# A change to a kernel

A Trainium2 kernel in raw Bass. Each change is traced through the code before it is run; then its result is given, and at the end why.

## The inputs

From the reference program:

~~~python
D_MODEL = 1024
BATCH = 1
SEQ = 256
DEPTH = 2
N_A = DEPTH // 2
N_B = DEPTH - N_A
GLA_HEADS = 4
GLA_QK = D_MODEL // 2
GLA_V = D_MODEL
GLA_HEAD_K = GLA_QK // GLA_HEADS
GLA_HEAD_V = GLA_V // GLA_HEADS
GATE_RANK = 16
GATE_TAU = 16.0
GLA_CHUNK = 64
GLA_IN = 2 * GLA_QK + 2 * GLA_V + GATE_RANK
SB_HEADS = 16
SB_HEAD_DIM = D_MODEL // SB_HEADS
BLOCK_Q = 128
D_FF = 4 * D_MODEL
DEEPNORM_ALPHA = (2.0 * DEPTH) ** 0.25
DEEPNORM_BETA = (8.0 * DEPTH) ** -0.25
LN_EPS = 1e-5
RMS_EPS = 1e-6
HEAD_DIM = 64
N_FOX_HEADS = D_MODEL // (2 * HEAD_DIM)
N_RET_HEADS = D_MODEL // (2 * HEAD_DIM)
FOX_WIDTH = N_FOX_HEADS * HEAD_DIM
RET_WIDTH = N_RET_HEADS * HEAD_DIM
MIX_WIDTH = FOX_WIDTH + RET_WIDTH
D_FF_2 = -(-8 * D_MODEL // (3 * 128)) * 128
CONV_WIDTH = 3
PLE_DIM = 256
Q_BLOCK = 128
RET_CHUNK = 128
ROPE_BASE = 10000.0
NORM_EPS = 1e-6
GN_EPS = 1e-5
IN_SIZES = (FOX_WIDTH, FOX_WIDTH, FOX_WIDTH, N_FOX_HEADS, RET_WIDTH, RET_WIDTH, RET_WIDTH, RET_WIDTH)
def setup_inputs(seed=0):
    out = dict(first_inputs(seed))
    for name, value in second_inputs(seed + 1).items():
        if name != "x":
            out[name + "_2"] = value
    return out
def setup_inputs(seed=0):
    import zlib
    import numpy as np
    out = dict(_drawn_inputs(seed))
    spreads = {}
    factors = {'gla_b_a': 4.48,
     'gla_norm_g': 8.0,
     'forget_bias_2': 25.52,
     'conv_b_2': 8.0,
     'ple_norm_w_2': 5.037}
    for name, (base, spread) in spreads.items():
        noise = np.random.default_rng([zlib.crc32(name.encode()), seed]).standard_normal(out[name].shape)
        drawn = base * np.exp(spread * noise) if base else spread * noise
        out[name] = __import__('jax').numpy.asarray(drawn.astype(out[name].dtype))
    for name, factor in factors.items():
        out[name] = (out[name] * factor).astype(out[name].dtype)
    return out
~~~

## The kernel

This version passes the check below. Parts that the changes do not touch are left out, as marked.

~~~python
import concourse.bass as bass
from concourse import mybir
from contextlib import ExitStack
import numpy as np
S = 256
D = 1024
NT = D // 128
FF = 4096
FF2 = 2816
DEPTH = 2
CW = 2048
N_UP = FF // 256
# ... lines 13 to 17 left out
GLA_H, SB_H, FOX_H, RET_H = 4, 16, 8, 8
# ... lines 19 to 41 left out
CONST = dict(ident=0, ones=128, blk=384, tri=512, neg=640, perm=768, scan=896, mask=1152, cos=1536, sin=1792, eps=2048, fold=2050)
NCONST = 2058
def build_program(nc, xT, xtok, lnp, wstream, wa1, wa2, wf, fbias, pT, params, consts, decay, out):
# ... lines 45 to 47 left out
    with ctx:
        def sb(name, shape, dt=f32):
            return ctx.enter_context(nc.sbuf_tensor(name, shape, dt))
        def sem(name):
            return ctx.enter_context(nc.semaphore(name))
        raw = sb("raw", [128, RAW, CW])
        whi = sb("whi", [128, SPLIT, CW], f32r)
        wlo = sb("wlo", [128, SPLIT, CW], f32r)
        hT = sb("hT", [128, NT, S])
        xs = sb("xs", [128, NT, 2, S], f32r)
        xhi, xlo = xs[:, :, 0, :], xs[:, :, 1, :]
        y = sb("y", [128, NT, S])
        sq = sb("sq", [128, NT, S])
        qT = sb("qT", [128, NT, S])
        kT = sb("kT", [128, NT, S])
        v = sb("v", [128, 2, D])
        gT = sb("gT", [128, NT, S])
        hhi = sb("hhi", [128, 3, 2, S], f32r)
        hlo = sb("hlo", [128, 3, 2, S], f32r)
        misc = sb("misc", [128, 3072])
        cst = sb("cst", [128, NCONST])
        pv = sb("pv", [128, NPV])
        wf_sb = sb("wf_sb", [128, DEPTH, NT, 32])
        wa1_sb = wf_sb[:, 0, :, :]
        fb_sb = sb("fb_sb", [FOX_H, DEPTH])
        low_rank = sb("low_rank", [128, 3, S])
        a1_sb, cum = low_rank[:, 0, :], low_rank[0:FOX_H, :, :]
        r_col = sb("r_col", [128, 2])
        ln_st = sb("ln_st", [128, 2, 5])
        stat = sb("stat", [128, 4, 8])
        pick = hhi[0:104, 0:2, :, :].rearrange("p a b (c m) -> p (a b c) m", m=128)
        cum_hl = hlo[0:104, 0, 0, :]
        def const(name, n):
            return cst[:, CONST[name]:CONST[name] + n]
        def par(name, i):
            return pv[:, PV[name] + i:PV[name] + i + 1]
        ident, blk, tri, neg, perm = (const(n, 128) for n in ("ident", "blk", "tri", "neg", "perm"))
# ... lines 85 to 90 stand in the diff
        yf, sqf, qf, kf, gf, hf = (flat(t) for t in (y, sq, qT, kT, gT, hT))
        wa2_sb = sqf[:, 1536:2048]
        rs = misc[:, 2048:3072]
        rs1 = misc[:, 2048:2304]
        dec = misc[:, 0:2048].rearrange("p (h s) -> p h s", h=RET_H)
        def wide(ap, n):
            return ap.unsqueeze(1).to_broadcast([ap.shape[0], n, ap.shape[1]])
        def pair(t, j):
            return t[:, 2 * j:2 * j + 2, :]
        def two(ap):
            return ap.rearrange("p (t s) -> p t s", t=2)
        acc = ctx.enter_context(nc.psum_tensor("acc", [128, NT, S], f32))
        ring = ctx.enter_context(nc.psum_tensor("ring", [128, 4, 512], f32))
        def bank(i):
# ... lines 105 to 109 left out
        raw_in = [sem(f"raw_in{i}") for i in range(RAW)]
        hi_made, lo_made = sem("hi_made"), sem("lo_made")
        chunk_used = sem("chunk_used")
        gemm_free = sem("gemm_free")
        const_in, wa1_in, par_in, dec_in, p_in = (sem(n) for n in ("const_in", "wa1_in", "par_in", "dec_in", "p_in"))
        x_in = [sem(f"x_in{q}") for q in range(4)]
        piece_in = [sem(f"piece_in{q}") for q in range(3)] + [raw_in[0]]
        piece_hi, piece_lo = sem("piece_hi"), sem("piece_lo")
        out_made, out_in = sem("out_made"), sem("out_in")
        acc_zero, acc_done, out_done = sem("acc_zero"), sem("acc_done"), sem("out_done")
        xh_made, x_made, h_made = sem("xh_made"), sem("x_made"), sem("h_made")
        y_made, mean_done, yc_made = sem("y_made"), sem("mean_done"), sem("yc_made")
        sq_made, var_done, rs_made = (sem(n) for n in ("sq_made", "var_done", "rs_made"))
        hid_cross, hid_sq, hid_hi, hid_lo = (sem(n) for n in ("hid_cross", "hid_sq", "hid_hi", "hid_lo"))
        a_cross, a_sum, g_cross, g_sum = (sem(n) for n in ("a_cross", "a_sum", "g_cross", "g_sum"))
        a_copied, conv_step, conv_made, gelu_made = (sem(n) for n in ("a_copied", "conv_step", "conv_made", "gelu_made"))
        prod_made, prod_hi, prod_lo = sem("prod_made"), sem("prod_hi"), sem("prod_lo")
        p_hi, p_lo, sig_made = sem("p_hi"), sem("p_lo"), sem("sig_made")
        wf_made, r_col_done, r_col_copied = sem("wf_made"), sem("r_col_done"), sem("r_col_copied")
        silu_made, sq_summed = sem("silu_made"), sem("sq_summed")
        z_scaled, gelu_scaled = sem("z_scaled"), sem("gelu_scaled")
        pick_made = sem("pick_made")
        proj_done = sem("proj_done")
        xt_in, gb_in = sem("xt_in"), sem("gb_in")
        ln_acc, ln_mean, ln_rs, ln_h, ln_T, ln_w = (sem("ln_" + n) for n in ("acc", "mean", "rs", "h", "T", "w"))
        dve_own, act_own, pool_own = sem("dve_own"), sem("act_own"), sem("pool_own")
        (a1_done, a1_copied, gate_done, g_ln, g_cum, g_exp, g_kend, g_dec, g_attd, g_attc, g_attm, g_ktd, g_ktc,
# ... lines 137 to 143 stand in the diff
            sem("fox_" + n) for n in ("log", "logit", "lnf", "cum", "z", "mx", "e", "p", "td", "tc", "o"))
        r_rot, r_rdy, r_s, r_m, r_o, r_c, r_mean, r_yc, r_sq, r_var, r_rs = (
            sem("ret_" + n) for n in ("rot", "rdy", "s", "m", "o", "c", "mean", "yc", "sq", "var", "rs"))
        def tok(t, half):
            return slice(t * D + half * 512, t * D + half * 512 + 512)
        def ln_bank(n, t, half):
            return acc_bank(2 * t + half) if n % 2 else bank(2 * t + half)
        def turn_bank(n, t, half):
            return bank(2 * t + half) if n % 2 else acc_bank(2 * t + half)
        def four(ap):
            return ap.rearrange("p (f s) -> p f s", f=4)
        def h_weighted(t, half):
            return four(kf[:, tok(t, half)])
# ... lines 157 to 160 left out
        def sb_bank(h):
            return acc_bank(2 + h % 2) if h // 2 % 3 == 0 else bank((h - 2) % 6)
# ... lines 163 to 171 left out
            def sync(self, ins):
                self.need(self.mark(ins))
        block = ctx.enter_context(nc.Block())
        @block.sync
        def _(sp):
            for q in range(4):
                sp.dma_start(pair(hT, q), xT[:, 2 * q:2 * q + 2, :]).then_inc(x_in[q], 16)
                sp.dma_start(raw[:, 0, piece(q)], wstream[0][:, piece(q)]).then_inc(piece_in[q], 16)
            for c in range(1, RAW):
                sp.dma_start(raw[:, c, :], wstream[c]).then_inc(raw_in[c], 16)
            with sp.Fori(1, N_CHUNKS // RAW) as m:
                for j in range(RAW):
                    sp.wait_ge(lo_made, m * RAW + (j + 1 - RAW))
                    sp.dma_start(raw[:, j, :], wstream[m * RAW + j]).then_inc(raw_in[j], 16)
            for c in range(N_CHUNKS // RAW * RAW, N_CHUNKS):
                sp.wait_ge(lo_made, c + 1 - RAW)
                sp.dma_start(raw[:, c % RAW, :], wstream[c]).then_inc(raw_in[c % RAW], 16)
            for j in range(4):
                sp.wait_ge(out_made, j + 1)
                sp.dma_start(out[:, 2 * j:2 * j + 2, :], pair(y, j)).then_inc(out_in, 16)
            sp.wait_ge(out_in, 4 * 16)
# ... lines 193 to 203 left out
        def split_lo(dve, c, m=0, per=RAW):
# ... lines 205 to 209 left out
            dve.tensor_tensor(wlo[:, c % SPLIT, :], raw[:, c % RAW, :], whi[:, c % SPLIT, :].bitcast(f32),
                              ALU.subtract).then_inc(lo_made, 1)
        @block.tensor
        def _(pe):
# ... lines 214 to 217 left out
            def gemm(c, b, x_need=None, tokens_out=False, m=0, turned=False):
# ... lines 219 to 221 left out
                if x_need is not None:
                    for k in range(NT):
# ... lines 224 to 227 left out
                        for t in range(2):
                            w = slice(k * 256 + t * 128, k * 256 + t * 128 + 128)
                            mm = three(outs[t], wh[:, w], wl[:, w], xhi[:, k, :], xlo[:, k, :], k == 0 and t == 0,
                                       k == NT - 1, skip_group_check=True)
# ... lines 232 to 242 left out
            def first_gemm():
                for q in range(4):
                    pe.wait_ge(*((piece_lo, q + 1) if q < 3 else (lo_made, 1)))
                    pe.wait_ge(x_made, q + 1)
                    for k in (2 * q, 2 * q + 1):
                        for t in range(2):
                            w = slice(k * 256 + t * 128, k * 256 + t * 128 + 128)
                            mm = three(bank(0)[:, t * 256:t * 256 + 256], whi[:, 0, w], wlo[:, 0, w], xhi[:, k, :],
                                       xlo[:, k, :], k == 0 and t == 0, k == NT - 1, skip_group_check=True)
                mm.then_inc(chunk_used, 1)
            def wide_gemm(c, b, x_need=None, mc=0, between=None):
# ... lines 254 to 257 left out
                for k, t in order:
# ... lines 259 to 263 left out
                    pe.matmul(bank(b + t)[:, 0:256], wl[:, w], xhi[:, k, :], start=k == 0, stop=False,
                              skip_group_check=True)
                    mm = pe.matmul(bank(b + t), wh[:, w], xs[:, k, :, :].rearrange("p a s -> p (a s)"), start=False,
                                   stop=k == NT - 1, skip_group_check=True)
                mm.then_inc(chunk_used, 1)
            def rows_gemm_half(c, X, t):
# ... lines 270 to 273 left out
                for k in range(NT):
# ... lines 275 to 277 left out
                    mm = three(bank(0)[:, t * 256:t * 256 + 256], xhi[:, k, at], xlo[:, k, at], wh[:, w], wl[:, w],
                               t == 0 and k == 0, k == NT - 1, skip_group_check=True)
                if t == 1:
                    mm.then_inc(chunk_used, 1)
            def wide_half(c, X, t):
# ... lines 283 to 286 left out
                for k in range(NT):
                    if k % 4 == 0:
                        pe.wait_ge(x_made, 4 * X + 2 * t + k // 4 + 1)
                    for f in range(2):
                        w, o = slice(k * 256 + f * 128, k * 256 + f * 128 + 128), two(bank(f))
                        pe.matmul(o[:, 0, at], wl[:, w], xhi[:, k, at], start=t == 0 and k == 0, stop=False,
                                  skip_group_check=True)
                        mm = pe.matmul(o[:, :, at], wh[:, w], xs[:, k, :, at], start=False, stop=k == NT - 1,
                                       skip_group_check=True)
                if t == 1:
                    mm.then_inc(chunk_used, 1)
            def rows_half(n, c, t, half, l1, l2, first, last, ks=range(2)):
                o, wh, wl = ln_bank(n, t, half), whi[:, c % SPLIT, :], wlo[:, c % SPLIT, :]
                for k in range(2):
                    w = slice(k * D + half * 512, k * D + half * 512 + 512)
                    at = slice(t * 128, t * 128 + 128)
                    pe.matmul(o, l1[:, k, at], wh[:, w], start=first and k == 0, stop=False, skip_group_check=True)
                    pe.matmul(o, l1[:, k, at], wl[:, w], start=False, stop=False, skip_group_check=True)
                    mm = pe.matmul(o, l2[:, k, at], wh[:, w], start=False, stop=last and k == 1, skip_group_check=True)
                return mm
            def busy(o, n):
                for _ in range(n):
                    pe.matmul(o, ident, cosT, start=True, stop=True, skip_group_check=True)
# ... lines 310 to 355 left out
            def down(c, s, mc=0, last=False):
                pe.wait_ge(lo_made, mc + (c + 1))
                for k in range(2):
                    for t in range(NT):
                        w = slice(k * D + t * 128, k * D + t * 128 + 128)
                        mm = three(acc[:, t, :], whi[:, c % SPLIT, w], wlo[:, c % SPLIT, w], hhi[:, s, k, :],
                                   hlo[:, s, k, :], False, False, skip_group_check=True)
# ... lines 363 to 374 left out
            def ple_projection(c, L):
                pe.wait_ge(lo_made, c + 1)
                pe.wait_ge(p_lo, L + 1)
                for j in range(4):
                    pe.wait_ge(y_made, 4 * (2 + 3 * L) + j + 1)
                    for k in range(2):
                        for t in (2 * j, 2 * j + 1):
                            w = slice(k * D + t * 128, k * D + t * 128 + 128)
                            mm = three(acc[:, t, :], whi[:, c % SPLIT, w], wlo[:, c % SPLIT, w], hhi[:, 2, k, :],
                                       hlo[:, 2, k, :], k == 0 and t % 2 == 0, k == 1, skip_group_check=True)
                    mm.then_inc(*((proj_done, 1) if j < 3 else (chunk_used, 1)))
            def product_by_rows(c0, X, before_high, after_first):
                for j in range(4):
# ... lines 388 to 390 left out
                    for half in range(2):
                        if j == 0 and half and before_high is not None:
                            pe.wait_ge(*before_high)
                        for k in range(2):
                            for t in range(4 * half, 4 * half + 4):
                                w = slice(k * D + t * 128, k * D + t * 128 + 128)
                                mm = three(bank(t // 2)[:, (t % 2) * 256:(t % 2) * 256 + 256], whi[:, c % SPLIT, w],
                                           wlo[:, c % SPLIT, w], xhi[:, 2 * j + k, :], xlo[:, 2 * j + k, :],
                                           j == 0 and k == 0 and t % 2 == 0, j == 3 and k == 1, skip_group_check=True)
# ... lines 400 to 418 left out
            def mlp(n, x_need, last_src, early):
                c0, free, h0, m1 = C_MLP[n], FREE[f"mlp{n}"], N_UP * n, 2 * n + 1
                def hid(i):
                    return hhi[:, i % 3, :, :], hlo[:, i % 3, :, :]
# ... lines 423 to 469 left out
            def score_pair(b0, b1, t, l, r):
                even, odd = slice(0, 64), slice(64, 128)
                pe.matmul(b0[:, 0:256], l[even, t, 0:128], r[even, t, :], start=True, stop=False, skip_group_check=True)
                pe.matmul(b1[:, 0:256], l[odd, t, 0:128], r[odd, t, :], start=True, stop=False, skip_group_check=True)
                m0 = pe.matmul(b0[:, 256:384], l[even, t, 128:256], r[even, t, 128:256], start=False, stop=False,
                               skip_group_check=True)
                m1 = pe.matmul(b1[:, 256:384], l[odd, t, 128:256], r[odd, t, 128:256], start=False, stop=False,
                               skip_group_check=True)
                return m0, m1
            def value_pair(t, col, W0, W1):
                o0, o1 = acc[0:64, t, :], acc[64:128, t, :]
                pe.matmul(o0, v[:, 0, col:col + 64], W0[:, 0:256], start=True, stop=False, skip_group_check=True)
                pe.matmul(o1, v[:, 0, col + 64:col + 128], W1[:, 0:256], start=True, stop=False, skip_group_check=True)
                pe.matmul(o0[:, 128:256], v[:, 1, col:col + 64], W0[:, 256:384], start=False, stop=True,
                          skip_group_check=True)
                return pe.matmul(o1[:, 128:256], v[:, 1, col + 64:col + 128], W1[:, 256:384], start=False, stop=True,
                                 skip_group_check=True)
            def by_fours(w):
                for k in range(NT):
                    mm = pe.matmul(acc[32 * (k % 4):32 * (k % 4) + 32, 0, :], w[:, k, :], hT[:, k, :], start=k < 4,
                                   stop=k >= 4, skip_group_check=True, tile_position=(0, 32 * (k % 4)))
# ... lines 491 to 494 left out
            def gate_logits():
                pe.wait_ge(a1_copied, 1)
                pe.wait_ge(par_in, 3 * 16)
                for h in range(GLA_H):
                    mm = pe.matmul(acc[:, 2 + h, :], wa2_sb[:, h * 128:h * 128 + 128], a1_sb,
                                   start=(h % 2 == 0), stop=True, skip_group_check=True)
# ... lines 501 to 516 left out
            keT = two(yf[:, 0:1024])
# ... lines 518 to 537 left out
            def output(h):
                for e in range(2):
                    ec = h * 256 + e * 128
                    for t in range(2):
                        pe.matmul(acc[:, 2 * h + e, t * 128:t * 128 + 128], v[:, t, ec:ec + 128],
                                  attm[:, t, h * 128:h * 128 + 128], start=True, stop=False, skip_group_check=True)
                        for n in (2 * t, 2 * t + 1):
                            if n:
                                sc = (n - 1) * 1024 + ec
                                mm = pe.matmul(acc[:, 2 * h + e, n * 64:n * 64 + 64], misc[:, sc:sc + 128],
                                               qT[:, h, n * 64:n * 64 + 64], start=False, stop=True,
                                               skip_group_check=True)
# ... lines 550 to 568 left out
            pe.wait_ge(gemm_free, FREE["gla_in"] + 12)
            variance(1)
            output(2)
            output(3)
            variance(2)
            variance(3)
            rows_product(0, C_GLA_O, 1, lambda: pe.wait_ge(g_rs, GLA_H), (0, 1), lambda: wide_half(C_MLP[0], 2, 0))
            mlp(0, 2, hf, lambda: rows_gemm_half(C_SB_IN, 3, 0))
            def sb_scores(p):
                if p >= 3:
                    pe.wait_ge(s_w, 2 * p - 4)
                else:
                    pe.wait_ge(gemm_free, FREE["sb_in"] + (9, 10, 12)[p])
                m0, m1 = score_pair(sb_bank(2 * p), sb_bank(2 * p + 1), p, kT, qT)
# ... lines 583 to 592 stand in the diff
                    pe.wait_ge(x_made, 4 * 4 + p // 2 - 1)
                pe.wait_ge(s_wm, 2 * p + 2)
                W0, W1 = (sqf[:, (h % 4) * 384:(h % 4) * 384 + 384] for h in (2 * p, 2 * p + 1))
                value_pair(p % 4, p * 128, W0, W1).then_inc(s_o, 2)
            def sb_second():
                sb_scores(1)
# ... lines 599 to 610 stand in the diff
                sb_values(p - 1)
                sb_sums(2 * p + 1)
            def last_values():
                sb_values(SB_H // 2 - 1)
                pe.wait_ge(s_w, SB_H)
            pe.wait_ge(s_w, SB_H - 4)
            rows_product(2, C_SB_O, 4, last_values, (1, 0), lambda: wide_half(C_MLP[1], 5, 0))
            mlp(1, 5, yf, None)
            for L in range(DEPTH):
                X = 6 + 4 * L
                def forget_logits():
                    if L == 0:
                        pe.wait_ge(wf_made, 1)
                    pe.wait_ge(y_made, 4 * 3 * L + 4)
                    by_fours(wf_sb[:, L, :, :]).then_inc(f_part, 1)
                def forget_fold():
                    pe.wait_ge(f_copied, L + 1)
                    pe.matmul(acc[0:FOX_H, 1, :], fold, a1_sb, start=True, stop=True,
                              skip_group_check=True).then_inc(f_log, 1)
                def scale_column():
                    pe.wait_ge(rs_made, 3 * L + 1)
                    for t in range(2):
                        mm = pe.matmul(acc[:, 4, t:t + 1], rs1[:, t * 128:t * 128 + 128], ident[:, 0:1],
                                       start=(t == 0), stop=True, skip_group_check=True)
                    mm.then_inc(r_col_done, 1)
                def rotate(n):
# ... lines 637 to 641 left out
                    for t in range(4, NT):
                        mm = pe.matmul(acc[:, t, :], perm, (kT if n else qT)[:, t, :], start=(t % 2 == 0),
                                       stop=True, skip_group_check=True)
                    mm.then_inc(r_rot, 1)
                def fox_scores(p):
# ... lines 647 to 652 left out
                    for part in range(4):
                        for h in (2 * p, 2 * p + 1):
                            b, r = bank(2 + h % 2), slice(64 * (h % 2), 64 * (h % 2) + 40)
                            q, k = qT[head(h), p, :], kT[head(h), p, :]
                            if part == 0:
                                pe.matmul(b[:, 0:128], q[:, 0:128], k[:, 0:128], start=True, stop=False,
                                          skip_group_check=True)
                            elif part == 1:
                                pe.matmul(b[:, 128:384], q[:, 128:256], k, start=False, stop=False,
                                          skip_group_check=True)
                            elif part == 2:
                                pe.matmul(b[:, 0:128], pick[r, h, :], cum_hl[r, 0:128], start=False, stop=False,
                                          skip_group_check=True)
                            else:
                                pe.matmul(b[:, 128:384], pick[r, h, :], cum_hl[r, :], start=False, stop=True,
                                          skip_group_check=True).then_inc(f_z, 1)
# ... lines 669 to 714 left out
                for j in range(2):
                    pe.wait_ge(r_c, 2 * L + j + 1)
                    pe.matmul(acc_bank(2 + j), blk, yf[:, 1024 + j * 512:1536 + j * 512], start=True,
# ... lines 718 to 734 left out
        def _(act):
# ... lines 736 to 753 left out
            def layer_norm(n, X, last=False):
                def scale(t):
                    act.wait_ge(ln_mean, 2 * n + t + 1)
                    st = ln_st[:, t, :]
                    own.sync(act.activation(gf[:, 0:1024], yf[:, t * D:t * D + D], ACT.Square, bias=st[:, 2:3],
# ... lines 759 to 761 left out
                def high(t, half):
# ... lines 763 to 769 left out
                for half in range(2):
                    high(0, half)
# ... lines 772 to 775 left out
                for half in range(2):
                    high(1, half)
# ... lines 778 to 806 left out
            def mlp(n):
# ... lines 808 to 811 left out
                def high(i, m=0):
                    s = i % 3
                    act.wait_ge(hid_sq, m * 6 + (h0 + i + 1))
                    act.copy(hhi[:, s, :, :], pair(qT, s)).then_inc(hid_hi, 1)
                def step(i, m=0):
# ... lines 817 to 819 left out
                    high(i, m)
# ... lines 821 to 823 left out
                high(0)
# ... lines 825 to 830 left out
            def ffn(L):
# ... lines 832 to 837 left out
                def a_crossed(c, i, m=0):
                    act.wait_ge(chunk_used, m * RAW + (c + 1))
                    act.copy(two(yf[:, 0:512]), cross_half(0)).then_inc(a_cross, 1)
                def g_crossed(c, i, m=0):
                    act.wait_ge(chunk_used, m * RAW + (c + 1))
                    act.copy(two(yf[:, 512:1024]), cross_half(2)).then_inc(g_cross, 1)
                def high(i, m=0):
                    s = i % 2
                    act.wait_ge(prod_made, m * 2 + (b + i + 1))
                    act.copy(hhi[:, s, :, :], two(gf[:, s * 512:s * 512 + 512])).then_inc(prod_hi, 1)
# ... lines 848 to 853 left out
                high(0)
                with act.Fori(0, (N_FF - 1) // 2) as m:
                    for i in range(1, 3):
# ... lines 857 to 863 left out
                        high(i, m)
# ... lines 865 to 876 left out
            act.dma_start(cst[:, :], consts).then_inc(const_in, 16)
# ... lines 878 to 892 left out
            def gate_exp():
                act.wait_ge(g_cum, 2)
                act.activation(yf[:, 0:1024], yf[:, 0:1024], ACT.Exp, scale=1 / 16).then_inc(g_exp, 1)
                act.activation(sqf[:, 0:1024], yf[:, 1024:2048], ACT.Exp, scale=1 / 16).then_inc(g_exp, 1)
                act.activation(sqf[:, 1024:2048], yf[:, 1024:2048], ACT.Exp, scale=-1 / 16).then_inc(g_exp, 1)
# ... lines 898 to 903 left out
            def keys_copied():
                act.wait_ge(g_ktd, 1)
                own.mark(act.copy(yf[:, 0:512], acc_bank(0)))
                act.copy(yf[:, 512:1024], acc_bank(1)).then_inc(g_ktc, 1)
# ... lines 908 to 952 left out
            def sb_logs(h):
                a = gf[:, (h % 5) * 384:(h % 5) * 384 + 384]
                act.wait_ge(s_abs, h + 1)
                own.sync(act.activation(a, a, ACT.Exp, scale=-1.0))
                act.activation(a, a, ACT.Ln, bias=1.0).then_inc(s_ln, 1)
            def sb_weights(h):
                act.wait_ge(s_lw, h + 1)
                if h >= 4:
                    act.wait_ge(s_o, h - 3)
                act.activation(sqf[:, (h % 4) * 384:(h % 4) * 384 + 384], sb_bank(h)[:, 0:384],
                               ACT.Exp).then_inc(s_w, 1)
            def sb_out_high(j):
                act.wait_ge(s_o, 4 * j + 4)
                act.copy(pair(xhi, j), pair(acc, j % 2)).then_inc(xh_made, 1)
            def sb_first():
                sb_logs(0)
                sb_logs(1)
            def sb_second():
                sb_logs(2)
                sb_logs(3)
# ... lines 973 to 985 stand in the diff
            layer_norm(2, 5)
            split_hi(act, C_SB_O + 3 + AHEAD)
            act.wait_ge(ln_h, 12)
            load_gb(3)
            mlp(1)
            layer_norm(3, 6, last=True)
            split_hi(act, C_MLP[1] + 2 * N_UP - 1 + AHEAD)
            for L in range(DEPTH):
                X = 6 + 4 * L
                if L:
                    act.wait_ge(p_lo, L)
                act.dma_start(two(gf[:, 1024:1536]), pT[L]).then_inc(p_in, 16)
                squares_of_h(3 * L)
# ... lines 999 to 1006 left out
                def p_high():
                    act.wait_ge(p_in, 16 * (L + 1))
                    act.copy(hhi[:, 2, :, :], two(gf[:, 1024:1536])).then_inc(p_hi, 1)
# ... lines 1010 to 1015 left out
                def v_evacuate(j, part):
# ... lines 1017 to 1019 left out
                    dest, b = v_part(part), bank(in_bank(j))
# ... lines 1021 to 1092 left out
        def _(dve):
            own = Own(dve, dve_own)
            def x_low(X, src, js=range(4)):
                for j in js:
                    dve.wait_ge(xh_made, 4 * X + j + 1)
                    dve.tensor_tensor(pair(xlo, j), src(j), pair(xhi, j).bitcast(f32), ALU.subtract).then_inc(x_made, 1)
# ... lines 1099 to 1104 left out
            def layer_norm(n, X, last=False):
                dest = yf if last else hf
                def residual(t, half):
# ... lines 1108 to 1111 left out
                    return own.mark(dve.scalar_tensor_tensor(yf[:, tok(t, half)], hf[:, tok(t, half)], ALPHA,
                                                             ln_bank(n, t, half), ALU.mult, ALU.add,
                                                             accum_out=ln_st[:, t, half:half + 1]))
                def centre(t):
                    st = ln_st[:, t, :]
                    dve.tensor_scalar(st[:, 2:3], st[:, 0:1], st[:, 1:2], -1 / D, ALU.add, ALU.mult).then_inc(ln_mean, 1)
                    dve.wait_ge(ln_mean, 2 * n + t + 1)
                    return [own.mark(dve.scalar_tensor_tensor(hf[:, tok(t, half)], yf[:, tok(t, half)], st[:, 2:3],
                                                              sqf[:, half * 512:half * 512 + 512], ALU.add, ALU.mult))
                            for half in range(2)]
                def normed(t, half, centred):
# ... lines 1123 to 1125 left out
                    dve.scalar_tensor_tensor(dest[:, tok(t, half)], hf[:, tok(t, half)], ln_st[:, t, 4:5],
                                             sqf[:, D + half * 512:D + half * 512 + 512], ALU.mult,
                                             ALU.add).then_inc(ln_h, 1)
# ... lines 1129 to 1133 left out
                def low(t, halves=range(2)):
                    for half in halves:
                        dve.wait_ge(xh_made, 4 * X + 2 * t + half + 1)
                        dve.tensor_tensor(x_part(xlo, t, half),
                                          h_weighted(t, half) if last else four(turn_bank(n, t, half)),
                                          x_part(xhi, t, half).bitcast(f32), ALU.subtract).then_inc(x_made, 1)
# ... lines 1140 to 1151 left out
                else:
                    low(0)
# ... lines 1154 to 1157 left out
                if not last:
                    low(1)
                    return
                weighted(1, 0)
                low(0, [0])
                weighted(1, 1)
                low(1, [0])
                low(0, [1])
                low(1, [1])
            def weighted_low(X, w, i0, js=range(4)):
                for j in js:
                    dve.wait_ge(xh_made, 4 * X + j + 1)
                    for t in (2 * j, 2 * j + 1):
                        ins = dve.scalar_tensor_tensor(xlo[:, t, :], hT[:, t, :], par(w, i0 + t),
                                                       xhi[:, t, :].bitcast(f32), ALU.mult, ALU.subtract)
                    ins.then_inc(x_made, 1)
            def sum_squares(n):
                dve.wait_ge(sq_made, 4 * n + 4)
                own.sync(dve.tensor_tensor(sq[:, 0:4, :], sq[:, 0:4, :], sq[:, 4:8, :], ALU.add))
                own.sync(dve.tensor_tensor(sq[:, 0:2, :], sq[:, 0:2, :], sq[:, 2:4, :], ALU.add))
                dve.tensor_tensor(sq[:, 0, :], sq[:, 0, :], sq[:, 1, :], ALU.add).then_inc(sq_summed, 1)
# ... lines 1179 to 1184 left out
            def mlp(n):
                c0, free, h0 = C_MLP[n], FREE[f"mlp{n}"], N_UP * n
                def hidden(i, m=0):
                    s = i % 3
                    dve.wait_ge(hid_cross, m * 6 + (h0 + i + 1))
                    dve.tensor_tensor(pair(kT, s), main_half(2 * (i % 2)), pair(qT, s), ALU.add).then_inc(gemm_free, 1)
# ... lines 1191 to 1195 left out
                    dve.tensor_tensor(hlo[:, s, :, :], pair(qT, s), hhi[:, s, :, :].bitcast(f32),
                                      ALU.subtract).then_inc(hid_lo, 1)
# ... lines 1198 to 1220 left out
            def ffn(L):
# ... lines 1222 to 1224 left out
                def a_part(c, i, m=0):
                    s = i % 2
                    at, half = yf[:, 1024:1536], yf[:, 0:512]
                    dve.wait_ge(a_cross, m * 2 + (b + i + 1))
                    dve.tensor_tensor(two(at), main_half(0), two(half), ALU.add).then_inc(a_sum, 1)
# ... lines 1230 to 1232 left out
                def conv(i, m=0):
                    s = i % 2
                    dve.wait_ge(a_copied, m * 2 + (b + i + 1))
                    for step in range(3):
                        for t in range(2):
# ... lines 1238 to 1241 left out
                            if step == 0:
                                bias = pv[:, bass.ds(tile + (PV["conv_b"] + L * FT), 1)]
                                ins = dve.tensor_scalar(o, qf[:, at:at + 256], w, bias, ALU.mult, ALU.add)
                            else:
                                ins = dve.scalar_tensor_tensor(o, qf[:, at:at + 256], w, o, ALU.mult, ALU.add)
# ... lines 1247 to 1249 left out
                def g_total(i, m=0):
                    dve.wait_ge(g_cross, m * 2 + (b + i + 1))
                    dve.tensor_tensor(two(yf[:, 1536:2048]), main_half(2), two(yf[:, 512:1024]), ALU.add).then_inc(g_sum, 1)
                def gated(c, i, m=0):
# ... lines 1254 to 1261 left out
                    dve.tensor_tensor(gf[:, s * 512:s * 512 + 512], kf[:, 1024 + s * 512:1536 + s * 512],
                                      yf[:, 1536:2048], ALU.mult).then_inc(prod_made, 1)
                def low(i, m=0):
# ... lines 1265 to 1267 left out
                    dve.tensor_tensor(hlo[:, s, :, :], two(gf[:, s * 512:s * 512 + 512]), hhi[:, s, :, :].bitcast(f32),
                                      ALU.subtract).then_inc(prod_lo, 1)
# ... lines 1270 to 1277 left out
                low(0)
                with dve.Fori(0, (N_FF - 1) // 2) as m:
                    for i in range(1, 3):
# ... lines 1281 to 1287 left out
                        low(i, m)
                split_lo(dve, c0 + 3 * N_FF - 1 + AHEAD)
            for q in range(4):
                x_low(0, lambda j: pair(hT, j), [q])
                dve.wait_ge(*((piece_hi, q + 1) if q < 3 else (hi_made, 1)))
                dve.tensor_tensor(wlo[:, 0, piece(q)], raw[:, 0, piece(q)], whi[:, 0, piece(q)].bitcast(f32),
                                  ALU.subtract).then_inc(piece_lo if q < 3 else lo_made, 1)
            for c in range(1, AHEAD + 3):
                split_lo(dve, c)
            b4 = yf[:, 1024:2048]
            dve.wait_ge(g_ln, 1)
            dve.wait_ge(par_in, 3 * 16)
            dve.wait_ge(const_in, 16)
            for h in range(GLA_H):
                n = own.mark(dve.tensor_scalar(yf[:, h * 256:h * 256 + 256], acc[:, 2 + h, :], par("b_a", h), 0.0,
                                               ALU.add, ALU.min))
            own.need(n)
            own.sync(dve.tensor_tensor(yf[:, 0:1024], yf[:, 0:1024], sqf[:, 0:1024], ALU.subtract))
            for h in range(GLA_H):
                s = slice(h * 256, h * 256 + 256)
                last = dve.tensor_tensor_scan(b4[:, s], scanm, yf[:, s], 0.0, ALU.mult, ALU.add)
# ... lines 1309 to 1311 left out
            dve.tensor_tensor(yf[:, 0:1024].rearrange("p (a c) -> p a c", c=64), b3[:, :, 63:64].to_broadcast([128, 16, 64]),
                              b3, ALU.subtract).then_inc(g_cum, 1)
# ... lines 1314 to 1331 left out
            for n in range(3):
                dve.wait_ge(g_ud, max(n + 1, 2))
                for h in range(GLA_H):
# ... lines 1335 to 1338 left out
                    else:
                        d = sqf[:, h * 256 + n * 64 + 63:h * 256 + n * 64 + 64]
                        ins = dve.scalar_tensor_tensor(misc[:, at:at + 256], misc[:, at - 1024:at - 768], d, u,
                                                       ALU.mult, ALU.add)
# ... lines 1343 to 1363 left out
            dve.wait_ge(x_made, 8)
            layer_norm(0, 2)
            split_lo(dve, C_GLA_O + 3 + AHEAD)
            mlp(0)
            layer_norm(1, 3)
            split_lo(dve, C_MLP[0] + 2 * N_UP - 1 + AHEAD)
            def sb_abs(h):
                s = (h % 5) * 384
                dve.wait_ge(s_z, h + 1)
                if h >= 5:
                    dve.wait_ge(s_sp, h - 4)
                z = sb_bank(h)[:, 0:384]
                dve.tensor_scalar(gf[:, s:s + 384].bitcast(i32), z.bitcast(i32), 0x7FFFFFFF, None,
                                  ALU.bitwise_and).then_inc(s_abs, 1)
# ... lines 1378 to 1413 stand in the diff
            for j in range(3):
                split_lo(dve, C_SB_O + j + AHEAD)
            layer_norm(2, 5)
            split_lo(dve, C_SB_O + 3 + AHEAD)
            mlp(1)
            layer_norm(3, 6, last=True)
            split_lo(dve, C_MLP[1] + 2 * N_UP - 1 + AHEAD)
            def add_to_h(j, psum):
                dve.tensor_tensor(pair(hT, j), pair(hT, j), psum, ALU.add).then_inc(y_made, 1)
            for L in range(DEPTH):
                X = 6 + 4 * L
                sum_squares(3 * L)
                split_lo(dve, C_IN[L] + AHEAD)
# ... lines 1427 to 1440 left out
                own.sync(dve.tensor_scalar(cum[:, 1, :], cum[:, 1, :], fb_sb[:, L:L + 1], 0.0, ALU.add, ALU.min))
                own.sync(dve.tensor_tensor(cum[:, 1, :], cum[:, 1, :], cum[:, 0, :], ALU.subtract))
                own.sync(dve.tensor_tensor_scan(cum[:, 2, :], cst[0:FOX_H, CONST["ones"]:CONST["ones"] + S], cum[:, 1, :],
                                                0.0, ALU.mult, ALU.add))
# ... lines 1445 to 1448 left out
                for a in (0, 64):
                    ins = dve.scalar_tensor_tensor(cum_hl[a + 32:a + 32 + FOX_H, :], cum[:, 2, :], -1.0,
                                                   cum_hl[0:FOX_H, :].bitcast(f32), ALU.mult, ALU.subtract)
# ... lines 1452 to 1457 left out
                def rotary(n):
# ... lines 1459 to 1462 left out
                    dve.tensor_tensor(t, t, turned, ALU.add).then_inc(r_rdy, 1)
                for j in range(4, 14):
# ... lines 1465 to 1471 left out
                    if j < 12 and j % 2 == 0:
                        for h in (j - 4, j - 3):
# ... lines 1474 to 1477 left out
                            own.mark(dve.tensor_tensor_reduce(P[:, 0:128], b[:, 0:128], maskadd[:, 0:128], 1.0, -3.0e38,
                                                              ALU.add, ALU.max, st[:, 0:1]))
                            own.sync(dve.tensor_tensor_reduce(P[:, 128:384], b[:, 128:384], maskadd[:, 128:384], 1.0,
                                                              -3.0e38, ALU.add, ALU.max, st[:, 1:2]))
# ... lines 1482 to 1493 left out
                    if j == 9:
                        dve.wait_ge(p_hi, L + 1)
                        dve.tensor_tensor(hlo[:, 2, :, :], two(gf[:, 1024:1536]), hhi[:, 2, :, :].bitcast(f32),
                                          ALU.subtract).then_inc(p_lo, 1)
# ... lines 1498 to 1509 left out
                for j in range(2):
                    dve.wait_ge(r_mean, 2 * L + j + 1)
                    dve.scalar_tensor_tensor(pair(y, 2 + j), pair(acc, 2 + j), -1 / 64, pair(y, 2 + j), ALU.mult,
                                             ALU.add).then_inc(r_yc, 1)
                split_lo(dve, C_OUT[L] + AHEAD)
                dve.wait_ge(r_yc, 2 * L + 2)
                for j in range(2):
                    r, t = rs[:, j * 512:j * 512 + 512], yf[:, 1024 + j * 512:1536 + j * 512]
# ... lines 1518 to 1557 left out
                split_lo(dve, C_GATE[L] + 4 + AHEAD)
            final_norm()
        @block.gpsimd
        def _(pool):
            own = Own(pool, pool_own)
            for t in range(2):
                pool.wait_ge(g_attc, t + 1)
                a = sqf[:, 1024 + t * 512:1536 + t * 512]
                own.sync(pool.affine_select(out=a, in_=a, compare_op=ALU.is_ge, fill=0.0, base=0,
                                            pattern=[[0, 4], [1, 128]], channel_multiplier=-1))
                b = a.rearrange("p (h c) -> p h c", h=4)[:, :, 64:128]
                pool.affine_select(out=b, in_=b, compare_op=ALU.is_ge, fill=0.0, base=-64,
                                   pattern=[[0, 4], [0, 64]], channel_multiplier=1).then_inc(g_attm, 1)
            def strict(buf):
# ... lines 1572 to 1585 stand in the diff
                own.sync(pool.memset(cum_hl.bitcast(f32), 0.0))
                for a in (0, 32, 64, 96):
                    r = slice(a, a + FOX_H)
                    ins = pool.tensor_copy(pick[r, :, :], ident[r, r].unsqueeze(2).to_broadcast([FOX_H, FOX_H, 128]))
                    if a == 96:
                        ins.then_inc(pick_made, 1)
def _tiles(a, n=None):
    return np.ascontiguousarray(a.reshape(-1, 128, a.shape[-1]).transpose(1, 0, 2))
def _cols(w):
    n = w.shape[1] // 256
    return w.reshape(NT, 128, n, 256).transpose(2, 1, 0, 3).reshape(n, 128, CW)
def _rows(w):
    n = w.shape[0] // 256
    return w.reshape(n, 2, 128, D).transpose(0, 2, 1, 3).reshape(n, 128, CW)
# ... lines 1600 to 1636 left out
def _constants():
# ... lines 1638 to 1645 left out
    parts = dict(ident=p == f, ones=np.ones((128, 256)), blk=p // 64 == f // 64, tri=-(p >= f).astype(float),
                 neg=-np.ones((128, 128)), perm=perm, scan=scan,
                 mask=np.concatenate([causal, np.zeros((128, 128)), causal], axis=1), cos=np.cos(ang), sin=np.sin(ang),
                 eps=np.tile([LN_EPS, RMS_EPS], (128, 1)), fold=p % 32 == np.arange(FOX_H)[None, :])
    assert list(parts) == list(CONST)
# ... lines 1651 to 1681 left out
~~~

## The check

Each version is built for the chip and then run in the instruction-level simulator with its race detector on. The run must end, and the outputs must be finite and agree with the reference within bounds. A version can fail by a data race, a semaphore race, a deadlock, NaN or inf, wrong values, a read of memory that it has not written, or a refusal by the build. The simulator fills memory that was never written with NaN and refuses most reads of bytes that still belong to an earlier tile.

## Change 1, to the kernel above

~~~diff
--- before.py
+++ after.py
@@ -85,6 +85,10 @@
         ones = const("ones", 128)
         fold = const("fold", FOX_H)
         cosT, sinT, scanm, maskadd = const("cos", S), const("sin", S), const("scan", S), const("mask", 384)
+        signs = sb("signs", [128, 256], f32r)
+        tri_r, neg_r = signs[:, 0:128], signs[:, 128:256]
+        def sp_part(t, h):
+            return t[:, :, :, :].rearrange("p a b s -> p (a b s)")[:, (h % 4) * 384:(h % 4) * 384 + 384]
         eps_col = {LN_EPS: const("eps", 1), RMS_EPS: const("eps", 2)[:, 1:2]}
         def flat(t):
             return t[:, :, :].rearrange("p t s -> p (t s)")
@@ -137,7 +141,8 @@
          g_ud, g_st, g_od, g_sq, g_var, g_rs) = (sem("gla_" + n) for n in (
              "a1_done", "a1_copied", "gate_done", "ln", "cum", "exp", "kend", "dec", "attd", "attc", "attm",
              "ktd", "ktc", "ud", "st", "od", "sq", "var", "rs"))
-        s_z, s_abs, s_ln, s_sp, s_L, s_lw, s_w, s_wm, s_o = (sem("sb_" + n) for n in ("z", "abs", "ln", "sp", "L", "lw", "w", "wm", "o"))
+        signs_made = sem("signs_made")
+        s_z, s_abs, s_ln, s_sp, s_hi, s_L, s_lw, s_w, s_wm, s_o = (sem("sb_" + n) for n in ("z", "abs", "ln", "sp", "hi", "L", "lw", "w", "wm", "o"))
         wf_in = sem("wf_in")
         f_part, f_copied = sem("fox_part"), sem("fox_copied")
         f_log, f_logit, f_ln, f_cum, f_z, f_mx, f_e, f_p, f_td, f_tc, f_o = (
@@ -583,10 +588,15 @@
                 m0.then_inc(s_z, 1)
                 m1.then_inc(s_z, 1)
             def sb_sums(h):
-                b, L = sb_bank(h), yf[:, (h % 4) * 384:(h % 4) * 384 + 384]
+                b = sb_bank(h)
+                high, low = (sp_part(t, h) for t in (hhi, hlo))
+                if h == 0:
+                    pe.wait_ge(signs_made, 1)
                 pe.wait_ge(s_L, h + 1)
-                pe.matmul(b[:, 0:384], tri, L, start=False, stop=False, skip_group_check=True)
-                pe.matmul(b[:, 128:256], neg, L[:, 256:384], start=False, stop=True,
+                for part in (high, low):
+                    pe.matmul(b[:, 0:384], tri_r, part, start=False, stop=False, skip_group_check=True)
+                pe.matmul(b[:, 128:256], neg_r, high[:, 256:384], start=False, stop=False, skip_group_check=True)
+                pe.matmul(b[:, 128:256], neg_r, low[:, 256:384], start=False, stop=True,
                           skip_group_check=True).then_inc(s_lw, 1)
             def sb_values(p):
                 if p >= 4:
@@ -599,12 +609,8 @@
                 sb_sums(0)
                 sb_sums(1)
             wide_product(C_SB_IN, 12, FREE["sb_in"], 3, range(4), {9: lambda: sb_scores(0), 10: sb_second}, True, wait_last=False)
-            sb_sums(2)
             sb_scores(2)
-            sb_sums(3)
-            sb_scores(3)
-            sb_values(0)
-            for p in range(2, SB_H // 2):
+            for p in range(1, SB_H // 2):
                 sb_sums(2 * p)
                 if p + 2 < SB_H // 2:
                     sb_scores(p + 2)
@@ -973,13 +979,14 @@
                 sb_weights(0)
                 sb_weights(1)
             evacuate(C_SB_IN, 12, sb_dest, {9: sb_first, 10: sb_second})
-            for h in range(4, SB_H):
-                sb_weights(h - 2)
-                sb_logs(h)
-                if h in (9, 13, 15):
-                    sb_out_high((9, 13, 15).index(h))
-            sb_weights(SB_H - 2)
-            sb_weights(SB_H - 1)
+            for p in range(1, SB_H // 2):
+                if p + 1 < SB_H // 2:
+                    sb_logs(2 * p + 2)
+                    sb_logs(2 * p + 3)
+                sb_weights(2 * p)
+                sb_weights(2 * p + 1)
+                if p in (3, 5, 7):
+                    sb_out_high((3, 5, 7).index(p))
             sb_out_high(3)
             load_gb(2)
             ahead(C_SB_O, 3)
@@ -1378,36 +1385,33 @@
             def sb_softplus(h):
                 s, a = (h % 4) * 384, gf[:, (h % 5) * 384:(h % 5) * 384 + 384]
                 dve.wait_ge(s_ln, h + 1)
+                dve.scalar_tensor_tensor(yf[:, s:s + 384], sb_bank(h)[:, 0:384], 0.0, a, ALU.max, ALU.add).then_inc(s_sp, 1)
+            def sb_low(h):
+                s = (h % 4) * 384
+                dve.wait_ge(s_hi, h + 1)
                 if h >= 4:
                     dve.wait_ge(s_lw, h - 3)
-                dve.scalar_tensor_tensor(yf[:, s:s + 384], sb_bank(h)[:, 0:384], 0.0, a, ALU.max, ALU.add).then_inc(s_sp, 1)
+                dve.tensor_tensor(sp_part(hlo, h), yf[:, s:s + 384], sp_part(hhi, h).bitcast(f32), ALU.subtract).then_inc(s_L, 1)
             def sb_out_low(j):
                 x_low(4, lambda i: pair(acc, i % 2), [j])
+            def both(f, h):
+                f(h)
+                f(h + 1)
             ahead(C_SB_IN, 10)
-            for h in (0, 1):
-                sb_abs(h)
-            for h in (0, 1):
-                sb_softplus(h)
+            both(sb_abs, 0)
+            both(sb_softplus, 0)
             split_lo(dve, C_SB_IN + 10 + AHEAD)
-            for h in (2, 3):
-                sb_abs(h)
-            for h in (2, 3):
-                sb_softplus(h)
+            both(sb_low, 0)
+            both(sb_abs, 2)
+            both(sb_softplus, 2)
             split_lo(dve, C_SB_IN + 11 + AHEAD)
-            sb_abs(4)
-            sb_abs(5)
-            sb_softplus(4)
-            sb_abs(6)
-            sb_abs(7)
-            sb_softplus(5)
-            sb_abs(8)
-            sb_abs(9)
-            for p in range(3, SB_H // 2):
-                sb_softplus(2 * p)
-                sb_softplus(2 * p + 1)
+            both(sb_abs, 4)
+            for p in range(1, SB_H // 2):
+                both(sb_low, 2 * p)
+                if p + 1 < SB_H // 2:
+                    both(sb_softplus, 2 * p + 2)
                 if p + 2 < SB_H // 2:
-                    sb_abs(2 * p + 4)
-                    sb_abs(2 * p + 5)
+                    both(sb_abs, 2 * p + 4)
                 if p in (4, 6, 7):
                     sb_out_low((4, 6, 7).index(p))
             sb_out_low(3)
@@ -1572,14 +1576,19 @@
                 d = buf.rearrange("p (b s) -> p b s", b=3)[:, 0:3:2, :]
                 return pool.affine_select(out=d, in_=d, compare_op=ALU.is_gt, fill=0.0, base=0,
                                           pattern=[[0, 2], [1, 128]], channel_multiplier=-1)
+            pool.wait_ge(const_in, 16)
+            pool.tensor_copy(signs[:, :], cst[:, CONST["tri"]:CONST["tri"] + 256]).then_inc(signs_made, 1)
             for h in range(SB_H + 2):
+                if h < SB_H:
+                    pool.wait_ge(s_sp, h + 1)
+                    own.sync(strict(yf[:, (h % 4) * 384:(h % 4) * 384 + 384]))
+                    if h >= 4:
+                        pool.wait_ge(s_lw, h - 3)
+                    pool.tensor_copy(sp_part(hhi, h), yf[:, (h % 4) * 384:(h % 4) * 384 + 384]).then_inc(s_hi, 1)
                 if h >= 2:
                     g = h - 2
                     pool.wait_ge(s_w, g + 1)
                     strict(sqf[:, (g % 4) * 384:(g % 4) * 384 + 384]).then_inc(s_wm, 1)
-                if h < SB_H:
-                    pool.wait_ge(s_sp, h + 1)
-                    strict(yf[:, (h % 4) * 384:(h % 4) * 384 + 384]).then_inc(s_L, 1)
             for L in range(DEPTH):
                 pool.wait_ge(chunk_used, C_IN[L] + 1)
                 own.mark(pool.memset(pick.bitcast(f32), 0.0))
~~~

### Trace

1. The hunks in order.
- Setup: new SBUF tensor `signs` [128,256] f32r, views `tri_r`, `neg_r`, and `sp_part`, which cuts `hhi`/`hlo` into four slots of 384.
- Semaphores: `signs_made` and `s_hi` are new.
- PE `sb_sums`: four f32r matmuls from `hhi`/`hlo` replace two fp32 ones from `yf`. The PE tail loop now starts at p=1, with `sb_scores(2)` ahead of it.
- ACT: logs and weights are handled by pairs.
- DVE: `sb_softplus` loses its `s_lw` wait, `sb_low` is new, and the order is by pairs.
- Pool: it makes `signs`, masks `yf` and copies into `hhi`. The softplus mask now comes before the weight mask in each trip.

2. Shapes and space. `hhi` is 3*2*256 = 1536 columns, so slots 0..3 end exactly at 1536. `signs` adds 1024 bytes per partition. The `ffn` lines `m * RAW` with two iterations of three chunks give RAW=6. SPLIT and NPV are left out. With SPLIT=3 the sum is 49152 (raw) + 49152 (whi, wlo) + 98304 (activations and misc) + 8232 + 2048 + 3072 + 184 = 210144, plus `pv`, plus 1024. The limit of about 208 KiB leaves about 1,600 bytes for `pv`, or about 400 columns. The conv entries take about 176 columns and the norms under 150, so it fits, though tightly; SPLIT=2 fits easily.

3. Who writes `signs`? Pool waits `const_in` 16 and copies `cst` columns 512..767. By CONST, `tri=512, neg=640`, so both matrices are covered. PE waits `signs_made` 1 at h=0. The values are 0 and -1, exact in any rounding.

4. Operands. The stationary and moving operands are both f32r, 384 columns is below 512, and the output stays in one bank. The scores opened the bank with `start=True` and all sums use `start=False`, so they accumulate. Pool touches only SBUF. Its copy into f32r has the same form as the `pick` copy. DVE reads `hhi` through `bitcast(f32)`, so low is the remainder of the actual high, and high+low times ±1 restores the softplus.

5. Is `yf` overwritten early, now that the `s_lw` wait is gone? PE no longer reads it. The remaining readers of slot h-4 are the Pool mask and copy and `sb_low(h-4)`. DVE order is low 0,1; softplus 2,3; low 2,3; softplus 4,5; low 4,5; softplus 6,7. Softplus(4) thus follows low(0), which waited `s_hi` 1, after the Pool mask and copy. At the end, softplus(15) follows low(11). Closed for the Pool mask and copy by `dve.wait_ge(s_hi, h + 1)`, and for `sb_low(h-4)` itself by softplus(h)'s wait `s_ln` h+1: ACT's logs waited `s_abs` h+1, and abs(h) is issued after low(h-4).

6. `hhi` and `hlo` reuse. Pool copy(4) waits `s_lw` 1, and sums(0) itself waited `s_L` 1, so both PE and DVE are done with high slot 0. low(4) waits the same count. Copy(15) waits `s_lw` 12, which is sums(11). The increment sits on the last of four matmuls, and the Trainium skill (TensorE page) states that matmuls complete in program order. The first copies follow `s_sp` 1, which follows `s_z` 1 on PE after all of mlp(0)'s down matmuls.

7. Pool read after write: `own.sync(strict(...))` waits before `tensor_copy`. DVE reads only after `s_hi`, and PE only after `s_L`, which carries the high copy transitively.

8. Does the startup deadlock? DVE runs softplus 0,1, then `split_lo(C_SB_IN+10+AHEAD)`, then low 0,1. PE's `sb_second` sums need `s_L` 1. If that split waited for a chunk that PE issues after the sums, the new order would hang. The bodies of `wide_product` and `split_lo` are left out. The waits `FREE+9` under key 9 and `FREE+10` under key 10 ask only for earlier chunks' evacuation, which suits a hook run after its own chunk, and the split with index 10 then needs no more than chunk 10. The printed lines do not show a cycle; some doubt remains.

9. First trips. ACT runs logs 2,3 (needs abs 2,3, after scores(1)), then weights 0,1. Pool h=2: `s_sp` 3, copy, then `s_w` 1. Pool h=3: copy, `s_w` 2, giving `s_wm` 2. DVE low 3 needs `s_hi` 4, which needs `s_w` 1, which needs sums(0), already fed. PE runs chunk 11, then scores(2) on `gemm_free` +12, which ACT supplies before logs 4. PE p=1: sums(2), scores(3) with `s_w` 2, values(0) with `s_wm` 2, sums(3). No cycle.

10. Middle trip. PE p=5: sums(10), scores(7) with `s_w` 10, values(4) with `s_wm` 10 and `x_made` 17, sums(11). `s_wm` 10 is g=9 at Pool h=11, needing softplus(11), done by DVE at p=4 after ACT logs 10,11, which are issued at ACT p=4 before weights 8. `x_made` 17 is `sb_out_low(0)` at DVE p=4, after `sb_out_high(0)` at ACT p=3 with `s_o` 4. It runs.

11. Last trips. PE p=7: sums(14), values(6) needs `s_wm` 14 (g=13, Pool h=15, copy 15 on `s_lw` 12) and `x_made` 18 (DVE p=6, ACT p=5 with `s_o` 8 from values(3)). Then sums(15), weights 14,15, `s_o` 12 from values(5), and low 2 on DVE after low 15. `last_values` needs `s_wm` 16, which Pool gives at h=17. The `s_o` waits of weights 12..15 ask for values up to (5), issued earlier.

12. PSUM banks. Pairs use acc 2/3, ring 0/1, ring 2/3 in turn; scores(p) waits `s_w` 2p-4, the weights of pair p-3. DVE's abs and softplus on pair p+1 are in other banks than PE's sums on pair p. Values 4 and 5 reuse acc bank 0 only after `x_made` 17, and values 6 and 7 reuse acc bank 1 only after `x_made` 18. Clear.

13. `gf` slots: abs(h) waits `s_sp` h-4, already earned by order: abs(8) follows softplus(7). After the phase, mlp(1)'s high copies on ACT follow weights(15), which saw `s_lw` 16. `s_w` 12 before the rows product covers ring 2/3.

14. No fault is established. The riskiest access is softplus(h) rewriting `yf` without `s_lw`, closed against the Pool mask and copy by the `s_hi` wait in `sb_low(h-4)`, and against `sb_low(h-4)` itself by softplus(h)'s own `s_ln` wait. Residual risks are the hidden hook position in step 8 and the space margin. The forecast is a pass.

Verdict before the run: it passes the check (chance of passing: 84 in 100).

### Result

The version passed the check. It also gave the right result on a Trainium2 chip.

## Why change 1 passed

A near version deadlocked:

~~~text
DeadlockException: Deadlock detected!
simulate(): machine quiescent with 42 timeline(s) still parked — deadlock:
  core 0 I-10287: parked on SemWait { wait: SyncWait { sync_type: semaphore, id: 203, ant_name: Some("sb_w"), wait_mode: sem_ge_imm, wait_value: Some(7), wait_reg: None }, receive_overhead_ns: 35 }
  core 0 I-10381: parked on SemWait { wait: SyncWait { sync_type: semaphore, id: 107, ant_name: Some("lo_made"), wait_mode: sem_ge_reg, wait_value: None, wait_reg: Some("SP_tmp_90") }, receive_overhead_ns: 0 }
[cut]
~~~

From that version to this one (the hunks that bear on the fault; 4 others are left out):

~~~diff
--- before.py
+++ after.py
@@ -1398,37 +1395,22 @@
             def sb_out_low(j):
                 x_low(4, lambda i: pair(acc, i % 2), [j])
+            def both(f, h):
+                f(h)
+                f(h + 1)
             ahead(C_SB_IN, 10)
-            for h in (0, 1):
-                sb_abs(h)
-            for h in (0, 1):
-                sb_softplus(h)
+            both(sb_abs, 0)
+            both(sb_softplus, 0)
             split_lo(dve, C_SB_IN + 10 + AHEAD)
-            sb_low(0)
-            sb_low(1)
-            for h in (2, 3):
-                sb_abs(h)
-            for h in (2, 3):
-                sb_softplus(h)
+            both(sb_low, 0)
+            both(sb_abs, 2)
+            both(sb_softplus, 2)
             split_lo(dve, C_SB_IN + 11 + AHEAD)
-            sb_low(2)
-            sb_low(3)
-            sb_abs(4)
-            sb_abs(5)
-            sb_softplus(4)
-            sb_abs(6)
-            sb_abs(7)
-            sb_softplus(5)
-            sb_low(4)
-            sb_abs(8)
-            sb_low(5)
-            sb_abs(9)
-            for p in range(3, SB_H // 2):
-                sb_softplus(2 * p)
-                sb_softplus(2 * p + 1)
+            both(sb_abs, 4)
+            for p in range(1, SB_H // 2):
+                both(sb_low, 2 * p)
+                if p + 1 < SB_H // 2:
+                    both(sb_softplus, 2 * p + 2)
                 if p + 2 < SB_H // 2:
-                    sb_abs(2 * p + 4)
-                    sb_abs(2 * p + 5)
-                sb_low(2 * p)
-                sb_low(2 * p + 1)
+                    both(sb_abs, 2 * p + 4)
                 if p in (4, 6, 7):
                     sb_out_low((4, 6, 7).index(p))
~~~

The fragile place is the loop between PE and DVE. In each PE trip, `sb_sums(2 * p)` precedes `sb_scores(p + 2)`, and the sums wait for `s_L`, which `sb_low` raises. On DVE, `sb_abs(2p+4)` waits for those scores. `sb_low(2 * p)` must therefore precede `sb_abs(2 * p + 4)`, and here `both(sb_low, 2 * p)` stands ahead of `both(sb_abs, 2 * p + 4)`. At p=3, low(6) lets sums(6) run, scores(5) follows, and only then does DVE need `s_z` 11 for abs(10).

The near version put `sb_abs(2 * p + 4)` ahead of `sb_low(2 * p)`. At p=3, DVE stops in abs(10) on `s_z` 11. PE stops in sums(6) on `s_L` 7, with scores(5) behind it. low(6) sits behind abs(10), so the cycle closes. ACT's weights(6) then lacks `s_lw` 7. Pool at h=8, with the weight mask first as in the kernel before change 1, needs `s_w` 7, which is the printed `sb_w` wait; in change 1's Pool order it would stop on `s_sp` 9 first, so the near version must still have had the old order. Only Pool's `pool.wait_ge(s_w, g + 1)` can ask for that odd value. The `lo_made` wait is the weight stream stalled behind DVE.

The rule comes from the code: each queue issues in its written order, so a wait may not stand ahead of the step that feeds it. The cut message does not print the PE and DVE waits; the counts lead to them. The DVE reordering alone was not run.

The trace in hindsight. The forecast was right. Steps 9 to 11 carried the verdict by running the counts for the first, middle and last trips. They never stated the decisive edge, low(2p) before abs(2p+4), for sums(2p) and scores(p+2). Step 14 named the rewrite of `yf` as the riskiest access, while the near version broke on queue order. Step 8 rested on left-out bodies of `wide_product` and `split_lo`, and step 2 on a guessed SPLIT, an inferred RAW and an estimated NPV. The build and run settle both doubts for this version.

To carry over. When a step is inserted between a producer and the matmul that consumes it in a software pipeline, check on that engine's queue that it stands ahead of every wait fed by work which the other engine issues after that matmul.
